# A change to a kernel

A Trainium2 kernel in Tile for eight cores. Each change is traced through the code before it is run; then its result is given, and at the end why.

## The inputs

From the reference program:

~~~python
D_MODEL = 1024
BATCH = 1
SEQ = 512
DEPTH = 2
DEC_BATCH = 1
DEC_SEQ = 256
PAST_LEN = 128
N_META = 16
BLOCK = 128
WINDOW = 128
N_HEADS = 8
N_KV_HEADS = 2
GQA_GROUP = N_HEADS // N_KV_HEADS
HEAD_DIM = 64
Q_DIM = N_HEADS * HEAD_DIM
KV_DIM = N_KV_HEADS * HEAD_DIM
POOL_DIM = D_MODEL // 2
POOL_WINDOWS = (2, 4, 8, 16)
N_POOL_GROUPS = len(POOL_WINDOWS)
POOL_GROUP = POOL_DIM // N_POOL_GROUPS
IN_DIM = Q_DIM + 2 * KV_DIM + POOL_DIM
MIX_DIM = Q_DIM + POOL_DIM
N_FOURIER_GROUPS = 4
FOURIER_GROUP = D_MODEL // N_FOURIER_GROUPS
D_FF = 2816
N_EVEN = (DEPTH + 1) // 2
N_ODD = DEPTH // 2
EPS = 1e-6
NEG_INF = -1e30
kernel_name = "hybrid_bidir_swa_pool_fnet_encoder"
_drawn_inputs = setup_float32
def setup_float32(seed: int = 0) -> dict:
    key = jax.random.key(0)
    ks = jax.random.split(key, 20)
    f32 = jnp.float32
    def nrm(k, shape, scale):
        return jax.random.normal(k, shape, f32) * scale
    def gain(k, shape):
        return 1.0 + 0.02 * jax.random.normal(k, shape, f32)
    return {
        "x_prompt": nrm(ks[0], (BATCH, SEQ, D_MODEL), 1.0),
        "x_sample": nrm(ks[1], (DEC_BATCH, DEC_SEQ, D_MODEL), 1.0),
        "meta_tokens": nrm(ks[2], (N_META, D_MODEL), 1.0),
        "norm_ffn1": gain(ks[3], (DEPTH, D_MODEL)),
        "ffn1_w_gate": nrm(ks[4], (DEPTH, D_MODEL, D_FF), D_MODEL ** -0.5),
        "ffn1_w_up": nrm(ks[5], (DEPTH, D_MODEL, D_FF), D_MODEL ** -0.5),
        "ffn1_w_down": nrm(ks[6], (DEPTH, D_FF, D_MODEL), D_FF ** -0.5),
        "norm_mix": gain(ks[7], (DEPTH, D_MODEL)),
        "w_in_ap": nrm(ks[8], (N_EVEN, D_MODEL, IN_DIM), D_MODEL ** -0.5),
        "attn_sink": nrm(ks[9], (N_EVEN, N_HEADS), 0.5),
        "pool_w": nrm(ks[10], (N_EVEN, N_POOL_GROUPS, POOL_GROUP, POOL_GROUP), POOL_GROUP ** -0.5),
        "pool_scale": gain(ks[11], (N_EVEN, POOL_DIM)),
        "w_out_ap": nrm(ks[12], (N_EVEN, MIX_DIM, D_MODEL), MIX_DIM ** -0.5),
        "w_out_fourier": nrm(ks[13], (N_ODD, D_MODEL, D_MODEL), D_MODEL ** -0.5),
        "norm_ffn2": gain(ks[14], (DEPTH, D_MODEL)),
        "ffn2_w_gate": nrm(ks[15], (DEPTH, D_MODEL, D_FF), D_MODEL ** -0.5),
        "ffn2_w_up": nrm(ks[16], (DEPTH, D_MODEL, D_FF), D_MODEL ** -0.5),
        "ffn2_w_down": nrm(ks[17], (DEPTH, D_FF, D_MODEL), D_FF ** -0.5),
        "norm_final": gain(ks[18], (D_MODEL,)),
    }
def setup_float32(seed=0):
    import zlib
    import numpy as np
    out = dict(_drawn_inputs(seed))
    spreads = {}
    factors = {'norm_ffn1': 5.222,
     'norm_mix': 3.657,
     'attn_sink': 60.352,
     'pool_scale': 5.024,
     'norm_ffn2': 6.078,
     'norm_final': 8.391}
    for name, (base, spread) in spreads.items():
        noise = np.random.default_rng([zlib.crc32(name.encode()), seed]).standard_normal(out[name].shape)
        drawn = base * np.exp(spread * noise) if base else spread * noise
        out[name] = __import__('jax').numpy.asarray(drawn.astype(out[name].dtype))
    for name, factor in factors.items():
        out[name] = (out[name] * factor).astype(out[name].dtype)
    return out
def setup_inputs():
    return {k: jnp.asarray(v).astype(jnp.bfloat16) for k, v in setup_float32(0).items()}
~~~

## The kernel

This version passes the check below. Parts that the changes do not touch are left out, as marked.

~~~python
import math
import ml_dtypes
import numpy as np
import concourse.bass as bass
import concourse.tile as tile
from concourse import mybir
BF = mybir.dt.bfloat16
F32 = mybir.dt.float32
I32 = mybir.dt.int32
AF = mybir.ActivationFunctionType
ALU = mybir.AluOpType
ALL = ("core_a", "core_b", "hbm")
GROUPS = [list(range(8))]
EPS = 1e-6
D = 1024
FF = 352
MT = [(0, 128), (128, 128), (256, 96)]
CH = [
    dict(name="P1", seq=0, pos=0, T=256, tiles=[(0, 128), (128, 128)]),
    dict(name="P2", seq=0, pos=256, T=272, tiles=[(0, 128), (128, 128), (256, 16)]),
    dict(name="S", seq=1, pos=0, T=272, tiles=[(0, 128), (128, 128), (256, 16)]),
]
SEQS = [528, 272]
SEQ_TILES = [[(128 * i, min(128, L - 128 * i)) for i in range((L + 127) // 128)] for L in SEQS]
# ... lines 25 to 39 left out
def _bf(a):
    return np.ascontiguousarray(np.asarray(a, dtype=np.float64).astype(np.float32).astype(ml_dtypes.bfloat16))
def _dft(n, rows, cols, scale, fn):
    k = (np.outer(rows, cols) % n).astype(np.float64)
    return fn(2 * np.pi * k / n) * scale
def _consts():
# ... lines 46 to 51 left out
    c["slopes"] = np.ascontiguousarray(np.tile((2.0 ** -(np.arange(8) + 1.0))[:, None, None], (1, 128, 1)).astype(np.float32))
# ... lines 53 to 57 left out
        nt = len(SEQ_TILES[s])
# ... lines 59 to 63 left out
    nt = sum(len(x) for x in SEQ_TILES)
    pb = np.zeros((8, 128, nt, 144))
    for r in range(8):
        w = (2, 4, 8, 16)[r // 2]
        j = 0
        for s, L in enumerate(SEQS):
            B = np.zeros((L, L))
# ... lines 71 to 82 left out
def kernel(tc, ins, outs):
# ... lines 84 to 86 left out
    def pool(name, bufs, psum=False):
        cm = tc.psum_pool(name=name, bufs=bufs) if psum else tc.sbuf_pool(name=name, bufs=bufs)
        pools.append(cm)
        return cm.__enter__()
    P = pool("persist", 1)
    X = pool("xload", 3)
    W = pool("work", 3)
    W2 = pool("work2", 2)
    PG = pool("pg", 2, True)
    PD = pool("pd", 3, True)
    PM = pool("pm", 1, True)
    def dma(out, in_, eng=None):
        return (eng or nc.sync).dma_start(out=out, in_=in_)
    def load(name, shape, dt, src, eng=None, tag=None):
        t = P.tile(shape, dt, name=name, tag=tag, bufs=3) if tag else P.tile(shape, dt, name=name)
        dma(t[:], src, eng)
        return t
    def x_rows(ch, off, n):
        src = ins["x_prompt"] if ch["seq"] == 0 else ins["x_sample"]
        a = ch["pos"] + off
        parts = []
        if a < 16:
            parts.append((0, 16 - a, ins["meta_tokens"][a:16, :]))
            parts.append((16 - a, n - (16 - a), src[0, 0 : a + n - 16, :]))
        else:
            parts.append((0, n, src[0, a - 16 : a - 16 + n, :]))
        return parts
    xt = {}
    def load_x(ci):
        for ti, (o, n) in enumerate(CH[ci]["tiles"]):
            t = X.tile([128, D], BF, name="xt", tag="xt", bufs=8)
            for p0, pn, src in x_rows(CH[ci], o, n):
                dma(t[p0 : p0 + pn, :], src)
            xt[ci, ti] = t
    wg, wu, wd = {}, {}, {}
    def load_w(f, l, which):
        k = (f, l)
        if which == "g":
            wg[k] = load("wg%d%d" % k, [128, 8, FF], BF, ins["ffn%d_w_gate" % f][l].rearrange("(k p) f -> p k f", p=128), tag="wg")
        elif which == "u":
            wu[k] = load("wu%d%d" % k, [128, 8, FF], BF, ins["ffn%d_w_up" % f][l].rearrange("(k p) f -> p k f", p=128), tag="wu")
        else:
            t = P.tile([128, 3, D], BF, name="wd%d%d" % k, tag="wd", bufs=3)
            src = ins["ffn%d_w_down" % f][l]
            dma(t[:, 0:2, :], src[0:256, :].rearrange("(k p) f -> p k f", p=128))
            dma(t[0:96, 2, :], src[256:352, :])
            wd[k] = t
    ident = P.tile([128, 128], BF, name="ident")
    grow = P.tile([8, 128], BF, name="grow")
    growb = P.tile([9, 128], BF, name="growb")
    gcol = P.tile([128, 17], F32, name="gcol")
    grow1 = P.tile([1, 128], BF, name="grow1")
    gcol1 = P.tile([128, 1], F32, name="gcol1")
    tiny = P.tile([1, 2], F32, name="tiny")
# ... lines 141 to 157 left out
    zeros = P.tile([128, 512], BF, name="zeros")
    nc.vector.memset(zeros[:], 0.0)
    ones = P.tile([128, 1], BF, name="ones")
    nc.vector.memset(ones[:], 1.0)
    hb = [P.tile([128, 8, c["T"] + 4], BF, name="hb" + c["name"]) for c in CH]
    own = [P.tile([128, c["T"] + 4], BF, name="own" + c["name"]) for c in CH]
    send = [P.tile([128, 8, c["T"]], BF, name="send" + c["name"]) for c in CH]
    recv = [P.tile([128, 8, c["T"]], BF, name="recv" + c["name"]) for c in CH]
    h = [P.tile([128, c["T"]], F32, name="h" + c["name"]) for c in CH]
    rbc = [None] * 3
    rtok = [None] * 3
    bg = []
    owner = []
    vt = [P.tile([128, 3], F32, name="v" + c["name"]) for c in CH]
    def drip(n=1):
        for _ in range(min(n, len(bg))):
            bg.pop(0)()
    def flush():
        drip(len(bg))
        del owner[:]
    def merge(old):
        new = bg[:]
        del bg[:]
        while old or new:
            if old:
                bg.append(old.pop(0))
            if new:
                bg.append(new.pop(0))
    def newton(v, r):
        d = {}
        def t(k, dt=F32):
            d[k] = W2.tile([128, 3], dt, name="n" + k, tag="n" + k)
            return d[k]
        def half_step(last):
            def f1():
                y = d["y"]
                nc.vector.tensor_tensor(t("a")[:], y[:], y[:], op=ALU.mult)
            def f2():
                nc.vector.scalar_tensor_tensor(t("b")[:], in0=d["a"][:], scalar=-0.5, in1=v[:], op0=ALU.mult, op1=ALU.mult)
            def f3():
                y = d["y"]
                o = r if last else t("z")
                nc.vector.scalar_tensor_tensor(o[:], in0=d["b"][:], scalar=1.5, in1=y[:], op0=ALU.add, op1=ALU.mult)
                d["y"] = o
            return [f1, f2, f3]
        def g1():
            nc.vector.tensor_single_scalar(t("s", I32)[:], v[:].bitcast(I32), 1, op=ALU.logical_shift_right)
        def g2():
            nc.vector.tensor_scalar(t("y")[:].bitcast(I32), d["s"][:], -1.0, float(0x5F3759DF), op0=ALU.mult, op1=ALU.add)
        return [g1, g2] + half_step(False) + half_step(True)
    def finish_stats(ci):
        owner.append(ci)
        r = W.tile([128, 3], F32, name="rt", tag="rt%d" % ci, bufs=2)
        rh = W.tile([128, 3], BF, name="rh", tag="rh%d" % ci, bufs=2)
        rl = W.tile([128, 3], BF, name="rl", tag="rl%d" % ci, bufs=2)
        rtok[ci] = (r, rh, rl)
        bg.extend(newton(vt[ci], r))
        bg.append(lambda: nc.vector.tensor_copy(rh[:], r[:]))
        bg.append(lambda: nc.vector.tensor_tensor(rl[:], r[:], rh[:], op=ALU.subtract))
    def seed_stats(ci, src):
        bg.append(lambda: nc.vector.tensor_scalar(vt[ci][:], src[:], 1.0 / D, EPS, op0=ALU.mult, op1=ALU.add))
    def prep_gains():
        ps = PM.tile([128, 16], BF, name="psg0", tag="pm")
        nc.tensor.transpose(ps[:, :8], grow[:], ident[:8, :8])
        nc.vector.tensor_copy(gcol[:, :8], ps[:, :8])
    def prep_gains2():
        ps = PM.tile([128, 16], BF, name="psg1", tag="pm")
        nc.tensor.transpose(ps[:, :9], growb[:], ident[:9, :9])
        nc.vector.tensor_copy(gcol[:, 8:17], ps[:, :9])
    sst = [P.tile([128, 3], F32, name="ss" + c["name"]) for c in CH]
    for t in sst:
        nc.vector.memset(t[:], 0.0)
    def pro_square(ci, ti):
        n = CH[ci]["tiles"][ti][1]
        x = xt[ci, ti]
        junk = W2.tile([128, D], BF, name="junk", tag="junk")
        if ci == 2 and ti == 1:
            nc.vector.tensor_tensor_reduce(junk[:n, :], x[:n, :], x[:n, :], 1.0, 0.0, ALU.mult, ALU.add, sst[ci][:n, ti : ti + 1])
        else:
            nc.scalar.activation(junk[:n, :], x[:n, :], AF.Square, accum_out=sst[ci][:n, ti : ti + 1])
    def pro_stats(ci):
        seed_stats(ci, sst[ci])
        finish_stats(ci)
    def pro_transpose(ci, spare=False):
        ch = CH[ci]
        for ti, (o, n) in enumerate(ch["tiles"]):
            x = xt[ci, ti]
            if spare:
                ps = PG.tile([128, 8, 128], BF, name="pst", tag="gu"[ti % 2])
            else:
                ps = PD.tile([128, 8, 128], BF, name="pst", tag="pd")
            for k in range(8):
                nc.tensor.transpose(ps[:, k, :n], x[:n, 128 * k : 128 * k + 128], ident[:n, :n])
            if (ci, ti) != (2, 1):
                nc.vector.tensor_tensor(hb[ci][:, :, o : o + n], ps[:, :, :n], gcol[:, 0:8].unsqueeze(2).broadcast_to([128, 8, n]), op=ALU.mult)
            else:
                for k in range(8):
                    nc.scalar.activation(hb[ci][:, k, o : o + n], ps[:, k, :n], AF.Copy, scale=gcol[:, k : k + 1])
    def pro_resid(ci):
        ch = CH[ci]
        ps2 = PM.tile([128, 512], BF, name="pst2", tag="pm")
        for ti, (o, n) in enumerate(ch["tiles"]):
            nc.tensor.transpose(ps2[:, o : o + n], xt[ci, ti][:n, bass.ds(pid_p * 128, 128)], ident[:n, :n])
        nc.scalar.copy(h[ci][:], ps2[:, : ch["T"]])
    def exchange_rs(ci):
        with tc.collective(replica_groups=GROUPS, shared_outs=[recv[ci][:]], sems=1, stream="c%d" % ci) as cc:
            inc = cc.remote_dma_broadcast_einops(recv[ci][:], send[ci][:], remote_sem=cc.sems[0], rearrange="R p S f -> S p R f")
            cc.wait_inc(cc.sems[0], inc, acquire=[recv[ci][:]])
    def exchange_ag(ci):
        with tc.collective(replica_groups=GROUPS, shared_outs=[hb[ci][:]], sems=1, stream="c%d" % ci) as cc:
            inc = cc.remote_dma_broadcast_einops(hb[ci][:], own[ci][:], remote_sem=cc.sems[0], repeat="R p f -> S p R f")
            cc.wait_inc(cc.sems[0], inc, acquire=[hb[ci][:]])
    relieve = [False]
    def publish1(ci, gain):
        T = CH[ci]["T"]
        sq = W.tile([128, 272], BF, name="sq", tag="sq")
        nc.scalar.activation(sq[:, :T], h[ci][:], AF.Square)
        if relieve[0]:
            nc.scalar.activation(own[ci][:, :T], h[ci][:], AF.Copy, scale=gain)
        else:
            nc.vector.tensor_scalar(own[ci][:, :T], h[ci][:], gain, None, op0=ALU.mult)
        return sq
    def token_sums(tl, sq, dst):
        ps = PM.tile([128, 4], F32, name="pss", tag="pm")
        nt = len(tl)
        full = sum(1 for _, n in tl if n == 128)
        for i, (o, n) in enumerate(tl):
            nc.tensor.matmul(ps[:n, i : i + 1], sq[:, o : o + n], ones[:], start=True, stop=True)
        cp = nc.scalar.copy if relieve[0] else nc.vector.tensor_copy
        cp(dst[:, 0:full], ps[:, :full])
        if full < nt:
            n = tl[-1][1]
            cp(dst[:n, full:nt], ps[:n, full:nt])
    def publish2(ci, sq):
        T = CH[ci]["T"]
        token_sums(CH[ci]["tiles"], sq, own[ci][:, T : T + 4])
        exchange_ag(ci)
    def norm_stats(ci, mix=False):
        T = CH[ci]["T"]
        old = []
        if mix:
            old = bg[:]
            del bg[:]
        else:
            flush()
        sv = W.tile([128, 3], F32, name="nsv", tag="nsv%d" % ci, bufs=2)
        bg.append(lambda: nc.vector.tensor_reduce(sv[:], hb[ci][:, :, T : T + 3].rearrange("p r t -> p t r"), axis=mybir.AxisListType.X, op=ALU.add))
        seed_stats(ci, sv)
        finish_stats(ci)
        merge(old)
    def norm_bc(ci):
        ch = CH[ci]
        if ci in owner:
            flush()
        _, rh, rl = rtok[ci]
        pb = PM.tile([128, 512], F32, name="prb", tag="pm")
        for i, (o, n) in enumerate(ch["tiles"]):
            for j, t in enumerate((rh, rl)):
                nc.tensor.matmul(pb[:, o : o + n], t[:n, i : i + 1].broadcast_to([n, 128]), ident[:n, :n], start=j == 0, stop=j == 1)
        b = W.tile([128, 272], F32, name="rb", tag="rb%d" % ci, bufs=1)
        nc.scalar.copy(b[:, : ch["T"]], pb[:, : ch["T"]])
        rbc[ci] = b
    scl = [0.5] * 3
    def ffn(ci, f, l, late=False, hooks={}, dve_evac=(2, 5), tanh=False):
        scl[ci] = 0.25 if tanh else 0.5
        T = CH[ci]["T"]
        key = (f, l)
        act = W2.tile([128, 3, 272], BF, name="act", tag="act")
        pgs, pus, pds, tg = {}, {}, {}, {}
        def hook(n):
            for fn in hooks.get(n, ()):
                fn()
        def gate(mi):
            m0, mn = MT[mi]
            pgs[mi] = pg = PG.tile([128, 512], F32, name="psg", tag="g")
            for k in range(8):
                nc.tensor.matmul(pg[:mn, :T], wg[key][:, k, m0 : m0 + mn], hb[ci][:, k, :T], start=k == 0, stop=k == 7)
        def up(mi):
            m0, mn = MT[mi]
            pus[mi] = pu = PG.tile([128, 512], F32, name="psu", tag="u")
            for k in range(8):
                nc.tensor.matmul(pu[:mn, :T], wu[key][:, k, m0 : m0 + mn], hb[ci][:, k, :T], start=k == 0, stop=k == 7)
        sg = {}
        def et(mi):
            m0, mn = MT[mi]
            sg[mi] = s = W.tile([128, 272], F32, name="sg", tag="sg")
            t = W.tile([128, 272], F32, name="tg", tag="tg")
            nc.vector.tensor_tensor(t[:mn, :T], pgs[mi][:mn, :T], rbc[ci][:mn, :T], op=ALU.mult)
            drip()
            if tanh:
                tg[mi] = t
                nc.scalar.activation(s[:mn, :T], t[:mn, :T], AF.Tanh, scale=0.5)
            else:
                nc.scalar.activation(s[:mn, :T], t[:mn, :T], AF.Silu)
        def eu(mi):
            m0, mn = MT[mi]
            if tanh:
                u = W.tile([128, 272], F32, name="sg2", tag="sg2")
                nc.vector.scalar_tensor_tensor(u[:mn, :T], in0=sg[mi][:mn, :T], scalar=1.0, in1=tg[mi][:mn, :T], op0=ALU.add, op1=ALU.mult)
                drip()
                sg[mi] = u
            nc.vector.tensor_tensor(act[:mn, mi, :T], pus[mi][:mn, :T], sg[mi][:mn, :T], op=ALU.mult)
            drip()
        def down(m, k0, k1):
            if k0 == 0:
                if m < 3 or m > 4:
                    pds[m] = PD.tile([128, 512], F32, name="psd", tag="pd")
                else:
                    pds[m] = PG.tile([128, 512], F32, name="psd", tag="gu"[m - 3])
            for ki in range(k0, k1):
                kn = MT[ki][1]
                nc.tensor.matmul(pds[m][:, :T], wd[key][:kn, ki, 128 * m : 128 * m + 128], act[:kn, ki, :T], start=ki == 0, stop=ki == 2)
        def evac(m):
            if m in dve_evac:
                nc.vector.tensor_copy(send[ci][:, m, :], pds[m][:, :T])
                drip()
            else:
                nc.scalar.copy(send[ci][:, m, :], pds[m][:, :T])
        gate(0)
        if not late:
            norm_bc(ci)
        hook("g0")
        up(0)
        if late:
            hook("p1")
            gate(1)
            hook("p2")
# ... lines 385 to 418 left out
    def reduce_a(ci):
        T = CH[ci]["T"]
        a = W2.tile([128, 4, 272], BF, name="ra", tag="ra", bufs=1)
        nc.vector.tensor_tensor(a[:, :, :T], recv[ci][:, 0:4, :], recv[ci][:, 4:8, :], op=ALU.add)
        drip()
        b = W2.tile([128, 2, 272], BF, name="rb2", tag="rb2", bufs=1)
        nc.vector.tensor_tensor(b[:, :, :T], a[:, 0:2, :T], a[:, 2:4, :T], op=ALU.add)
        drip()
        half[ci] = b
    def reduce_steps(ci):
        T = CH[ci]["T"]
        st = {}
        def s0():
            st["a"] = a = W2.tile([128, 4, 272], BF, name="ra", tag="ra", bufs=1)
            nc.vector.tensor_tensor(a[:, :, :T], recv[ci][:, 0:4, :], recv[ci][:, 4:8, :], op=ALU.add)
            drip()
        def s1():
            st["b"] = b = W2.tile([128, 2, 272], BF, name="rb2", tag="rb2", bufs=1)
            nc.vector.tensor_tensor(b[:, :, :T], st["a"][:, 0:2, :T], st["a"][:, 2:4, :T], op=ALU.add)
            drip()
        def s2():
            st["c"] = c = W2.tile([128, 272], F32, name="rc", tag="rc", bufs=1)
            nc.vector.tensor_tensor(c[:, :T], st["b"][:, 0, :T], st["b"][:, 1, :T], op=ALU.add)
            drip()
        def s3():
            st["d"] = d = W2.tile([128, 272], F32, name="rd", tag="rd", bufs=1)
            nc.vector.scalar_tensor_tensor(d[:, :T], in0=st["c"][:, :T], scalar=scl[ci], in1=rbc[ci][:, :T], op0=ALU.mult, op1=ALU.mult)
            drip()
        def s4():
            nc.vector.tensor_tensor(h[ci][:], h[ci][:], st["d"][:, :T], op=ALU.add)
            drip()
        return s0, s1, s2, s3, s4
    def reduce_b(ci, kind):
        T = CH[ci]["T"]
        b = half[ci]
        c = W2.tile([128, 272], F32, name="rc", tag="rc", bufs=1)
        nc.vector.tensor_tensor(c[:, :T], b[:, 0, :T], b[:, 1, :T], op=ALU.add)
        drip()
        if kind == "ffn":
            d = W2.tile([128, 272], F32, name="rd", tag="rd", bufs=1)
# ... lines 459 to 465 left out
    w_in = P.tile([128, 8, 256], BF, name="w_in")
    w_o = P.tile([128, 8, 128], BF, name="w_o")
    w_pg = P.tile([128, 4, 128], BF, name="w_pg")
    wpl = P.tile([128, 4, 128], BF, name="wpl")
    wplT = P.tile([128, 4, 128], BF, name="wplT")
    negd = P.tile([128, 384], BF, name="negd")
    bias = P.tile([128, 384], F32, name="abias")
    slp1 = P.tile([128, 1], F32, name="slp1")
    sinkb = P.tile([128, 1], BF, name="sinkb")
    sink = P.tile([128, 1], F32, name="sink")
    poolb = P.tile([128, 8, 144], BF, name="poolb")
    sbufs = [P.tile([128, 385], F32, name="s_%d" % i) for i in range(3)]
# ... lines 478 to 491 left out
    def prep_mixer():
        pg1 = PD.tile([128, 2], BF, name="pg1", tag="pd")
        nc.tensor.transpose(pg1[:, 0:1], grow1[:], ident[:1, :1])
        nc.vector.tensor_copy(gcol1[:], pg1[:, 0:1])
        nc.vector.tensor_scalar(bias[:], negd[:], slp1[:], None, op0=ALU.mult)
        nc.vector.tensor_scalar(sink[:], sinkb[:], -1.0, None, op0=ALU.mult)
        for s in sbufs:
            nc.vector.tensor_copy(s[:, 384:385], sink[:])
        pt = PD.tile([128, 4, 128], BF, name="wplT", tag="pd")
        for g in range(4):
            nc.tensor.transpose(pt[:, g, :], wpl[:, g, :], ident[:])
        nc.vector.tensor_tensor(wplT[:], pt[:], gcol[:, G_PS : G_PS + 4].unsqueeze(2).broadcast_to([128, 4, 128]), op=ALU.mult)
    def prep_mixer2():
        for hf in range(2):
            pw = PD.tile([128, 4, 128], F32, name="pwc", tag="pd")
            for q in range(4):
                r = 4 * hf + q
                nc.tensor.matmul(pw[64:128, q, :], wplT[:, r // 2, 64 * (r % 2) : 64 * (r % 2) + 64], w_pg[:, r // 2, :], start=True, stop=True)
            nc.scalar.copy(w_o[64:128, 4 * hf : 4 * hf + 4, :], pw[64:128])
    qT = [P.tile([64, L], BF, name="qT%d" % s) for s, L in enumerate(SEQS)]
    kT = [P.tile([64, L], BF, name="kT%d" % s) for s, L in enumerate(SEQS)]
    vu = [[P.tile([128, 128], BF, name="vu%d_%d" % (s, i)) for i in range(len(SEQ_TILES[s]))] for s in range(2)]
    mixT = [P.tile([128, c["T"]], BF, name="mixT" + c["name"]) for c in CH]
    def in_proj(ci):
# ... lines 516 to 518 left out
        def qk():
            st["pq"] = pq = PD.tile([128, 512], F32, name="pqk", tag="pd")
            for k in range(8):
                nc.tensor.matmul(pq[:, :T], w_in[:, k, 0:128], hb[ci][:, k, :T], start=k == 0, stop=k == 7)
        def v(i):
            o, n = ch["tiles"][i]
            st["v", i] = pv = PD.tile([128, 512], F32, name="pvu", tag="pd")
            for k in range(8):
                nc.tensor.matmul(pv[:n, :128], hb[ci][:, k, o : o + n], w_in[:, k, 128:256], start=k == 0, stop=k == 7)
        def ve(i):
            o, n = ch["tiles"][i]
            nc.scalar.activation(vu[s][(pos + o) // 128][:n, :], st["v", i][:n, :128], AF.Copy, scale=rtok[ci][0][:n, i : i + 1])
        def qke():
            pq = st["pq"]
            nc.vector.scalar_tensor_tensor(qT[s][:, pos : pos + T], in0=pq[0:64, :T], scalar=-0.125, in1=rbc[ci][0:64, :T], op0=ALU.mult, op1=ALU.mult)
            drip()
            nc.vector.tensor_tensor(kT[s][:, pos : pos + T], pq[64:128, :T], rbc[ci][64:128, :T], op=ALU.mult)
            drip()
        return qk, v, ve, qke
    class Attn:
        def __init__(self, s, i):
            self.s, self.i = s, i
            L = SEQS[s]
            self.q0, self.qn = SEQ_TILES[s][i]
            self.k0, self.k1 = max(0, self.q0 - 128), min(L, self.q0 + 256)
            self.kn = self.k1 - self.k0
            self.lo = 384 - self.kn
            self.kts = [j for j in range(len(SEQ_TILES[s])) if self.k0 <= SEQ_TILES[s][j][0] < self.k1]
        def score_pe(self):
            s, qn = self.s, self.qn
            self.ps = PG.tile([128, 512], F32, name="pqk2", tag="g")
            nc.tensor.matmul(self.ps[:qn, : self.kn], qT[s][:, self.q0 : self.q0 + qn], kT[s][:, self.k0 : self.k1], start=True, stop=True)
        def score(self, sb):
            qn, lo = self.qn, self.lo
            c0 = self.k0 - (self.q0 - 128)
            m = W.tile([128, 1], F32, name="am", tag="am")
            nc.vector.tensor_tensor_reduce(sb[:qn, lo:384], self.ps[:qn, : self.kn], bias[:qn, c0 : c0 + self.kn], 1.0, sink[:qn, :], ALU.add, ALU.min, m[:qn, :])
            drip()
            self.pe = W.tile([128, 385], BF, name="ape", tag="ape")
            self.den = W.tile([128, 1], F32, name="aden", tag="aden")
            nc.scalar.activation(self.pe[:qn, lo:385], sb[:qn, lo:385], AF.Exp, bias=m[:qn, :], scale=-1.0, accum_out=self.den[:qn, :])
        def normalize(self):
            qn, lo = self.qn, self.lo
            rec = W.tile([128, 1], F32, name="arec", tag="arec")
            nc.vector.reciprocal(rec[:qn, :], self.den[:qn, :])
            drip()
            self.pn = W.tile([128, 384], BF, name="apn", tag="apn")
            nc.vector.tensor_scalar(self.pn[:qn, lo:384], self.pe[:qn, lo:384], rec[:qn, :], None, op0=ALU.mult)
            drip()
        def flip(self):
            s, qn = self.s, self.qn
            pt = PM.tile([128, 3, 128], BF, name="apt", tag="pm")
            self.pT = W.tile([128, 3, 128], BF, name="apT", tag="apT")
            for a, j in enumerate(self.kts):
                ko, kk = SEQ_TILES[s][j]
                c = self.lo + ko - self.k0
                nc.tensor.transpose(pt[:kk, a, :qn], self.pn[:qn, c : c + kk], ident[:qn, :qn])
            nf = sum(1 for j in self.kts if SEQ_TILES[s][j][1] == 128)
            if nf:
                nc.scalar.copy(self.pT[:, :nf, :qn], pt[:, :nf, :qn])
            if nf < len(self.kts):
                kk = SEQ_TILES[s][self.kts[-1]][1]
                nc.scalar.copy(self.pT[:kk, nf, :qn], pt[:kk, nf, :qn])
        def mix(self):
            s, i, qn, q0 = self.s, self.i, self.qn, self.q0
            self.po = po = PG.tile([128, 512], F32, name="apo", tag="u")
            base = 0 if s == 0 else len(SEQ_TILES[0])
            srcs = [(i, 8, 0, qn)]
            if i > 0:
                srcs.append((i - 1, 136, 0, min(8, qn)))
            if i + 1 < len(SEQ_TILES[s]):
                srcs.append((i + 1, 0, qn - 8, 8))
            for a, (j, b0, o0, w) in enumerate(srcs):
                kk = SEQ_TILES[s][j][1]
# ... lines 593 to 596 left out
        def put(self):
            ci = 2 if self.s else (0 if self.i < 2 else 1)
            q0 = self.q0 - CH[ci]["pos"]
            nc.scalar.copy(mixT[ci][:, q0 : q0 + self.qn], self.po[:, : self.qn])
    def mix_ag(ci):
        with tc.collective(replica_groups=GROUPS, shared_outs=[recv[ci][:]], sems=1, stream="c%d" % ci) as cc:
            inc = cc.remote_dma_broadcast_einops(recv[ci][:], mixT[ci][:], remote_sem=cc.sems[0], repeat="R p f -> S p R f")
            cc.wait_inc(cc.sems[0], inc, acquire=[recv[ci][:]])
    def out_proj(ci):
        T = CH[ci]["T"]
        pf = PD.tile([128, 512], F32, name="pso", tag="pd")
        for r in range(8):
            nc.tensor.matmul(pf[:, :T], w_o[:, r, :], recv[ci][:, r, :], start=r == 0, stop=r == 7)
        nc.vector.tensor_tensor(h[ci][:], h[ci][:], pf[:, :T], op=ALU.add)
        drip()
    wf = P.tile([128, 8, 128], BF, name="wf")
    dftf = P.tile([128, 2, 2, 256], BF, name="dftf")
    dftl = [P.tile([128, len(SEQ_TILES[s]), 2, L], BF, name="dftl%d" % s) for s, L in enumerate(SEQS)]
    wcs = P.tile([128, 8, 256], BF, name="wcs")
    ftok = [[P.tile([128, 256], BF, name="ft%d_%d" % (s, i)) for i in range(len(SEQ_TILES[s]))] for s in range(2)]
    def gate_tile(t):
        v = t[:].rearrange("p a b -> p (a b)") if len(t.shape) == 3 else t[:].rearrange("p a b c -> p (a b c)")
        nc.vector.memset(v[0:1, 0:1], 0.0)
    def load_wf():
        gate_tile(wf)
        gate_tile(dftf)
        dma(wf[:], ins["w_out_fourier"][0].rearrange("(k p) f -> p k f", p=128))
        dma(dftf[:], cst["dftf"][:, :, :, :])
    def load_dft(s):
        gate_tile(dftl[s])
        dma(dftl[s][:], cst["dftl%d" % s][:, :, :, :])
    def prep_fourier(cs, m):
        wv = wf[:].rearrange("p (g k) f -> p g k f", k=2)
        ov = wcs[:].rearrange("p (g m) f -> p g m f", m=2)
        pw = PD.tile([128, 4, 128], F32, name="pwf", tag="pd")
        for k in range(2):
            nc.tensor.matmul(pw[:], dftf[:, cs, k, 128 * m : 128 * m + 128], wv[:, :, k, :], start=k == 0, stop=k == 1)
        nc.scalar.copy(ov[:, :, m, 128 * cs : 128 * cs + 128], pw[:])
    def fourier1(ci):
        ch = CH[ci]
        s, pos = ch["seq"], ch["pos"]
        flush()
        for i, (o, n) in enumerate(ch["tiles"]):
            pf = PG.tile([128, 512], F32, name="pf1", tag="g" if i % 2 else "u")
            for k in range(8):
                nc.tensor.matmul(pf[:n, :256], hb[ci][:, k, o : o + n], wcs[:, k, :], start=k == 0, stop=k == 7)
            nc.scalar.activation(ftok[s][(pos + o) // 128][:n, :], pf[:n, :256], AF.Copy, scale=rtok[ci][0][:n, i : i + 1])
    def fourier2(ci):
        ch = CH[ci]
        T, s, pos = ch["T"], ch["seq"], ch["pos"]
        pf = PD.tile([128, 512], F32, name="pf2", tag="pd")
        nt = len(SEQ_TILES[s])
        for i, (o, n) in enumerate(SEQ_TILES[s]):
            for cs in range(2):
                nc.tensor.matmul(pf[:, :T], ftok[s][i][:n, 128 * cs : 128 * cs + 128], dftl[s][:n, i, cs, pos : pos + T], start=i == 0 and cs == 0, stop=i == nt - 1 and cs == 1)
        nc.vector.tensor_tensor(h[ci][:], h[ci][:], pf[:, :T], op=ALU.add)
    fins = [[(16, 128), (144, 112)], [(0, 128), (128, 128), (256, 16)], [(16, 128), (144, 128)]]
    finw = [260, 388, 276]
    fin = [P.tile([128, w], BF, name="fin%d" % i) for i, w in enumerate(finw)]
    finall = [hb[0], P.tile([128, 8, finw[1]], BF, name="fina1"), hb[2]]
    def fin_init():
        for ci in range(3):
            nc.gpsimd.memset(fin[ci][:], 0.0)
    def fin_pub(ci, sq):
        tl = fins[ci]
        nt = len(tl)
        pt = PD.tile([128, 512], BF, name="pft", tag="pd")
        for i, (o, n) in enumerate(tl):
            nc.tensor.transpose(pt[:n, 128 * i : 128 * i + 128], own[ci][:, o : o + n], ident[:])
        full = sum(1 for _, n in tl if n == 128)
        nc.scalar.copy(fin[ci][:, : 128 * full], pt[:, : 128 * full])
        if full < nt:
            n = tl[-1][1]
            nc.scalar.copy(fin[ci][:n, 128 * full : 128 * nt], pt[:n, 128 * full : 128 * nt])
        token_sums(tl, sq, fin[ci][:, 128 * nt : 128 * nt + 4])
        with tc.collective(replica_groups=GROUPS, shared_outs=[finall[ci][:]], sems=1, stream="c%d" % ci) as cc:
            inc = cc.remote_dma_broadcast_einops(finall[ci][:], fin[ci][:], remote_sem=cc.sems[0], repeat="R p f -> S p R f")
            cc.wait_inc(cc.sems[0], inc, acquire=[finall[ci][:]])
    identf = P.tile([128, 128], F32, name="identf")
    gfin = P.tile([128, 128], BF, name="gfin")
    facc = P.tile([128, 2], F32, name="facc")
    def fin_init2():
        nc.vector.memset(facc[:], 0.0)
        nc.vector.memset(gfin[0:1, 0:1], 0.0)
        dma(gfin[:], ins["norm_final"][:].rearrange("(o p) -> o p", o=1).broadcast_to([128, 128]))
        nc.scalar.copy(identf[:], ident[:])
    halves = [fins[0][0], fins[0][1]]
    FW = 130
    def flat(t, a, n, w):
        return t[:].rearrange("p a b -> p (a b)")[:, a : a + n * w].rearrange("p (a b) -> p a b", a=n)
    hs = [flat(send[0], 0, 8, 128), flat(send[0], 1024, 8, 112)]
    hr = [flat(recv[0], 0, 8, 128), flat(recv[0], 1024, 8, 112)]
    hf = [fin[0][:, 0:FW], fin[0][:, FW : 2 * FW]]
    ha = [flat(hb[0], 0, 8, FW), flat(hb[0], 8 * FW, 8, FW)]
    ptl = {}
    def ffn_last(f, l, hooks):
        ci = 0
        T = CH[ci]["T"]
        c0 = halves[0][0]
        key = (f, l)
        act = W2.tile([128, 3, 272], BF, name="act", tag="act")
        pgs, pus, sg = {}, {}, {}
        def hook(n):
            for fn in hooks.get(n, ()):
                fn()
        def proj(w, mi, tag, d):
            m0, mn = MT[mi]
            d[mi] = p = PG.tile([128, 512], F32, name="psl", tag=tag)
            for k in range(8):
                nc.tensor.matmul(p[:mn, c0:T], w[key][:, k, m0 : m0 + mn], hb[ci][:, k, c0:T], start=k == 0, stop=k == 7)
        def et(mi):
            mn = MT[mi][1]
            s = W.tile([128, 272], F32, name="sg", tag="sg")
            t = W.tile([128, 272], F32, name="tg", tag="tg")
            nc.vector.tensor_tensor(t[:mn, c0:T], pgs[mi][:mn, c0:T], rbc[ci][:mn, c0:T], op=ALU.mult)
            drip()
            nc.scalar.activation(s[:mn, c0:T], t[:mn, c0:T], AF.Silu)
            sg[mi] = s
        def es(mi):
            mn = MT[mi][1]
            u = W.tile([128, 272], F32, name="sg2", tag="sg2")
            nc.vector.scalar_tensor_tensor(u[:mn, c0:T], in0=sg[mi][:mn, c0:T], scalar=0.5, in1=rbc[ci][:mn, c0:T], op0=ALU.mult, op1=ALU.mult)
            drip()
            sg[mi] = u
        def eu(mi):
            mn = MT[mi][1]
            nc.vector.tensor_tensor(act[:mn, mi, c0:T], pus[mi][:mn, c0:T], sg[mi][:mn, c0:T], op=ALU.mult)
            drip()
        def down(p, q, a, k0, k1):
            o, n = halves[a]
            for j in range(4):
                m = 4 * q + j
                for ki in range(k0, k1):
                    kn = MT[ki][1]
                    nc.tensor.matmul(p[:, j, :n], wd[key][:kn, ki, 128 * m : 128 * m + 128], act[:kn, ki, o : o + n], start=ki == 0 and j == 0, stop=ki == 2 and j == 3)
        def evac(p, q, a):
            n = halves[a][1]
            (nc.vector.tensor_copy if q else nc.scalar.copy)(hs[a][:, 4 * q : 4 * q + 4, :], p[:, :, :n])
        proj(wg, 0, "g", pgs)
        norm_bc(ci)
        hook("g0")
        proj(wu, 0, "u", pus)
        et(0)
        es(0)
        eu(0)
        proj(wg, 1, "g", pgs)
        hook("m0")
        proj(wu, 1, "u", pus)
        et(1)
        hook("u1")
        es(1)
        eu(1)
        hook("m1")
        proj(wg, 2, "g", pgs)
        et(2)
        hook("e2")
        es(2)
        hook("g2")
        proj(wu, 2, "u", pus)
        eu(2)
        hook("m2")
        pd = {(0, q): PD.tile([128, 4, 128], F32, name="pdl", tag="pd") for q in range(2)}
        down(pd[0, 0], 0, 0, 0, 2)
        down(pd[0, 1], 1, 0, 0, 2)
        for a in range(2):
            if a:
                pd[1, 0] = PD.tile([128, 4, 128], F32, name="pdl", tag="pd")
                pd[1, 1] = PG.tile([128, 4, 128], F32, name="pdl", tag="g")
            for q in range(2):
                down(pd[a, q], q, a, 0 if a else 2, 3)
                evac(pd[a, q], q, a)
            with tc.collective(replica_groups=GROUPS, shared_outs=[hr[a]], sems=1, stream="c%d" % (2 * a)) as cc:
                inc = cc.remote_dma_broadcast_einops(hr[a], hs[a], remote_sem=cc.sems[0], rearrange="R p S f -> S p R f")
                cc.wait_inc(cc.sems[0], inc, acquire=[hr[a]])
            hook("d%d" % a)
        for a in range(2):
            o, n = halves[a]
            ptl[a] = PG.tile([128, 512], F32, name="ptl", tag="u")
            nc.tensor.matmul(ptl[a][:n, :128], h[0][:, o : o + n], identf[:], start=True, stop=False)
    def fin_half(a):
        o, n = halves[a]
        pt = ptl[a]
        for r in range(8):
            nc.tensor.matmul(pt[:n, :128], hr[a][:, r, :], ident[:], start=False, stop=r == 7)
        j = W2.tile([128, D], BF, name="junk", tag="junk")
        nc.scalar.activation(j[:n, :128], pt[:n, :128], AF.Square, accum_out=facc[:n, a : a + 1])
        nc.vector.tensor_tensor(hf[a][:n, 0:128], pt[:n, :128], gfin[:n, :], op=ALU.mult)
        nc.vector.tensor_copy(hf[a][:, 128:129], facc[:, a : a + 1])
        with tc.collective(replica_groups=GROUPS, shared_outs=[ha[a]], sems=1, stream="c%d" % (2 * a)) as cc:
            inc = cc.remote_dma_broadcast_einops(ha[a], hf[a], remote_sem=cc.sems[0], repeat="R p f -> S p R f")
            cc.wait_inc(cc.sems[0], inc, acquire=[ha[a]])
    def out_half(a):
        o, n = halves[a]
        sv = W.tile([128, 1], F32, name="hsv", tag="hsv%d" % a, bufs=1)
        vv = W.tile([128, 1], F32, name="hvv", tag="hvv%d" % a, bufs=1)
        rt = W.tile([128, 1], F32, name="hrt", tag="hrt%d" % a, bufs=1)
        r = W.tile([128, 1], F32, name="hr", tag="hr%d" % a, bufs=1)
        nc.vector.tensor_reduce(sv[:], ha[a][:, :, 128:129].rearrange("p r t -> p t r"), axis=mybir.AxisListType.X, op=ALU.add)
        nc.vector.tensor_scalar(vv[:], sv[:], 1.0 / D, EPS, op0=ALU.mult, op1=ALU.add)
        nc.scalar.activation(rt[:], vv[:], AF.Sqrt)
        nc.vector.reciprocal(r[:], rt[:])
        ot = X.tile([128, D], BF, name="ot", tag="xt", bufs=8)
        dst = ot[:n].rearrange("p (r f) -> p r f", r=8)
        src = ha[a][:n, :, 0:128]
        nc.scalar.activation(dst[:, 6:8], src[:, 6:8], AF.Copy, scale=r[:n])
        nc.vector.tensor_scalar(dst[:, 0:6], src[:, 0:6], r[:n], None, op0=ALU.mult)
        dma(outs[0][0, o - 16 : o - 16 + n, :], ot[:n])
    def fin_stats(ci, last=False):
        nt = len(fins[ci])
        r = W.tile([128, 3], F32, name="rf", tag="rf%d" % ci, bufs=1)
        sv = W.tile([128, 3], F32, name="fsv", tag="fsv%d" % ci, bufs=1)
        rtok[ci] = (r, None, None)
        flush()
        part = finall[ci][:, :, 128 * nt : 128 * nt + nt]
        bg.append(lambda: nc.vector.tensor_reduce(sv[:, :nt], part.rearrange("p r t -> p t r"), axis=mybir.AxisListType.X, op=ALU.add))
        if last:
            bg.append(lambda: nc.vector.tensor_scalar(vt[ci][:, :nt], sv[:, :nt], 1.0 / D, EPS, op0=ALU.mult, op1=ALU.add))
            rt = W.tile([128, 3], F32, name="frt", tag="frt%d" % ci, bufs=1)
            bg.append(lambda: nc.scalar.activation(rt[:, :nt], vt[ci][:, :nt], AF.Sqrt))
            bg.append(lambda: nc.vector.reciprocal(r[:, :nt], rt[:, :nt]))
        else:
            bg.append(lambda: nc.vector.tensor_scalar(vt[ci][:, :nt], sv[:, :nt], 1.0 / D, EPS, op0=ALU.mult, op1=ALU.add))
            bg.extend(newton(vt[ci], r))
    def fin_out(ci, engs):
        flush()
        for i, (o, n) in enumerate(fins[ci]):
            ot = X.tile([128, D], BF, name="ot", tag="xt", bufs=8)
            dst = ot[:n].rearrange("p (r f) -> p r f", r=8)
            src = finall[ci][:n, :, 128 * i : 128 * i + 128]
            sc = rtok[ci][0][:n, i : i + 1]
            if engs[i] == "v":
                nc.vector.tensor_scalar(dst, src, sc, None, op0=ALU.mult)
            elif engs[i] == "s":
                nc.scalar.activation(dst[:, 5:8], src[:, 5:8], AF.Copy, scale=sc)
                nc.vector.tensor_scalar(dst[:, 0:5], src[:, 0:5], sc, None, op0=ALU.mult)
            else:
                nc.scalar.activation(dst, src, AF.Copy, scale=sc)
            a0 = CH[ci]["pos"] + o - 16
            dma(outs[CH[ci]["seq"]][0, a0 : a0 + n, :], ot[:n])
    def pub(ci, kind, gain):
        st = {}
        def b():
            reduce_b(ci, "ffn" if kind == "fin" else kind)
        def c():
            st["sq"] = publish1(ci, gain)
        def d():
            publish2(ci, st["sq"])
        def e():
            fin_pub(ci, st["sq"])
        return (lambda: reduce_a(ci)), b, c, (e if kind == "fin" else d)
    def col(i):
        return gcol[:, i : i + 1]
    def later(f, l, q):
        def go():
# ... lines 851 to 853 left out
            tile_ = P.tile([128, w, D if q == "d" else FF], BF, name="%s%d%d" % (t, f, l), tag=t, bufs=3)
# ... lines 855 to 865 left out
    def steady(prev, kind, gain, nxt, load=(), extra={}):
        hk = {}
        if prev is not None:
            a, b, c, d = pub(prev, kind, gain)
            hk = {"u1": [a] + list(load), "g2": [b], "m2": [c], "d1": [d]}
        if nxt is not None:
            hk["u0"] = [lambda: norm_stats(nxt)]
        for k, v in extra.items():
            hk[k] = hk.get(k, []) + v
        return hk
    def table(fn):
        nc.scalar.activation(tiny[:, 1:2], tiny[:, 0:1], fn)
    def warm(n):
        ps = PM.tile([128, 512], F32, name="pwarm", tag="pm")
        for _ in range(n):
            nc.tensor.matmul(ps[:], zeros[:, 0:128], zeros[:], start=True, stop=True)
    A = [Attn(0, i) for i in range(5)] + [Attn(1, i) for i in range(3)]
    turn = {t: k for k, t in enumerate((5, 6, 7, 4, 3, 2, 1, 0))}
    def seq(*fns):
        def go():
            for f in fns:
                f()
        return go
    def S(t):
        return lambda: A[t].score(sbufs[turn[t] % 3])
    def K(t):
        return lambda: A[t].score_pe()
    def Z(t):
        return lambda: A[t].normalize()
    def F(t):
        return lambda: A[t].flip()
    def N(t):
        return seq(A[t].normalize, A[t].flip)
    def hot(n):
        def go():
            for _ in range(n):
                ps = PD.tile([128, 512], F32, name="phot", tag="pd")
                nc.tensor.matmul(ps[:], zeros[:, 0:128], zeros[:], start=True, stop=True)
        return go
    def M(t):
        return lambda: A[t].mix()
    def U(t):
        return lambda: A[t].put()
    def NS(ci):
        return lambda: norm_stats(ci)
    def NB(ci):
        return lambda: norm_bc(ci)
    def MA(ci):
        return lambda: mix_ag(ci)
    def mixed(ci, first, gain):
        st = {}
        def c():
            st["sq"] = publish1(ci, gain)
        return (lambda: first(ci)), c, (lambda: publish2(ci, st["sq"]))
    def early(prev, kind, gain, extra={}, last="g2"):
        a, b, c, d = pub(prev, kind, gain)
        hk = {"u0": [a], "m0": [b], "u1": [c], last: [d]}
        for k, v in extra.items():
            hk[k] = hk.get(k, []) + v
        return hk
    def run():
# ... lines 927 to 946 left out
        for q in (3, 4, 7):
            hk["d%d" % q] = [lambda: drip(2)]
        ffn(1, 1, 0, late=True, hooks=hk)
        fin_init()
# ... lines 951 to 957 left out
        ffn(0, 1, 0, tanh=True, dve_evac=(), hooks={
            "g0": [qk, NB(2), qke], "u0": vs + [K(5), a], "m0": [S(5), K(6), b],
            "u1": [Z(5), S(6), c, load_wf], "m1": [F(5), K(7), Z(6), S(7)],
            "g2": [F(6), M(5), U(5), d, Z(7)], "m2": [M(6), U(6), F(7)],
            "d1": [M(7), U(7), MA(2)], "d2": [NS(1), drip], "d3": [lambda: drip(2)], "d4": [lambda: drip(2), prep_mixer2],
            "d5": [lambda: drip(2)], "d6": [lambda: drip(2)]})
        a, b, c, d = pub(0, "ffn", col(G_MIX[0]))
        qk1, v1, ve1, qke1 = ip[1]
# ... lines 966 to 984 left out
        Z(3)()
        hot(2)()
        M(4)()
        U(4)()
        F(3)()
        b()
        c()
        hot(2)()
        M(3)()
        U(3)()
        norm_stats(2)
        d()
        hot(2)()
        qk0, v0, ve0, qke0 = ip[0]
        vs0 = [f for i in range(2) for f in (lambda i=i: v0(i), lambda i=i: ve0(i))]
        ffn(2, 2, 0, late=True, tanh=True, dve_evac=(), hooks={
            "g0": [lambda: norm_stats(0, mix=True)], "u0": [qk0], "m0": [NB(0), qke0] + vs0 + [K(2)], "u1": [S(2)],
            "m1": [K(1), S(1), Z(2)],
            "g2": [F(2), K(0), S(0), Z(1)], "m2": [M(2), U(2), MA(1), F(1), Z(0)],
            "d1": [M(1), U(1), F(0)], "d3": [M(0), U(0), MA(0)], "d6": [o[1], oc[1]], "d7": [od[1]]})
        relieve[0] = False
        table(AF.Silu)
        prep_fourier(*pieces[0])
        prep_fourier(*pieces[1])
# ... lines 1009 to 1014 left out
        od[0]()
        flush()
        prep_fourier(*pieces[3])
        b()
        c()
        ffn(1, 2, 0, late=True, hooks={
            "u1": [d, later(1, 1, "g"), later(1, 1, "u")], "m1": [NS(0)]})
        ffn(0, 2, 0, hooks=steady(1, "ffn", gcol1[:], 2, load=[later(1, 1, "d"), later(2, 1, "g")]))
        ffn(2, 1, 1, hooks=steady(0, "ffn", gcol1[:], 1, load=[later(2, 1, "u")]))
        ffn(1, 1, 1, hooks=steady(2, "ffn", col(G_MIX[1]), 0, load=[lambda: load_dft(1), later(2, 1, "d")]))
        f2, fc, fd = zip(*[mixed(c, fourier2, col(G_F2[1])) for c in range(3)])
        ffn(0, 1, 1, hooks=early(1, "ffn", col(G_MIX[1]), extra={
            "g0": [NS(2)], "u1": [lambda: load_dft(0)], "m1": [lambda: fourier1(2)], "m2": [f2[2], fc[2]],
            "d0": [fd[2]], "d3": [NS(1)]}))
        fourier1(1)
        norm_stats(2)
        a, b, c, d = pub(0, "ffn", col(G_MIX[1]))
        ffn(2, 2, 1, late=True, hooks={
            "g0": [a, b, c, fin_init2], "u0": [d], "g2": [NS(0)], "m2": [lambda: fourier1(0)],
            "d1": [f2[1], fc[1]], "d3": [f2[0], fd[1]], "d5": [fc[0]]})
        fd[0]()
        norm_stats(1)
        hot(4)()
        a, b, c, d = pub(2, "fin", col(G_FIN))
        ffn(1, 2, 1, late=True, hooks={"p1": [flush], "p2": [a], "u0": [b], "m0": [c], "u1": [NS(0)], "d0": [d]})
        r0, r1, r2, r3, r4 = reduce_steps(1)
        a, b, c, e = pub(1, "fin", col(G_FIN))
        ffn_last(2, 1, {
            "m0": [lambda: fin_stats(2)], "u1": [r0], "m1": [r1], "e2": [r2], "m2": [r3, r4, c],
            "d1": [e, lambda: fin_out(2, "vv"), lambda: table(AF.Sqrt)]})
        hot(3)()
        fin_half(0)
        fin_half(1)
        fin_stats(1, last=True)
        fin_out(1, "vvv")
        out_half(0)
        out_half(1)
    ET = mybir.EngineType
    with tc.manual_schedule(engines={ET.PE, ET.Activation, ET.DVE}):
        run()
    for cm in reversed(pools):
        cm.__exit__(None, None, None)
~~~

## The check

Each version is built for the chip and then run in the instruction-level simulator with its race detector on. The run must end, and the outputs must be finite and agree with the reference within bounds. A version can fail by a data race, a semaphore race, a deadlock, NaN or inf, wrong values, a read of memory that it has not written, or a refusal by the build. The simulator fills memory that was never written with NaN and refuses most reads of bytes that still belong to an earlier tile. Tile gives a tile its slot at its first write; tiles of one tag take their slots in the order in which the code first writes them, while other ready work may be reordered; a deadlock over slots is found when the kernel is built. The race detector takes semaphore waits and drains, with what follows from them, as order. Queue order serves between TensorE's matmuls and transposes, except in the row-tile case below; on another engine it does not order a compute instruction's write after an earlier compute instruction's read, whatever the distance. It also counts as data races, when nothing orders them, two engines on one PSUM bank and 32-partition quadrant, reads included; two matmuls from different row tiles of one tiling mode into one bank and quadrant; and two Pool instructions in which different Q7 cores both read or both write the same 16 partitions, the cores being counted from each operand's start partition. A wait on an engine's compute instruction covers its earlier compute instructions. Most reads of SBUF or PSUM bytes last written under another tensor's name are refused, padding included.

## Change 1, to the kernel above

~~~diff
--- before.py
+++ after.py
@@ -280,11 +280,12 @@
     def token_sums(tl, sq, dst):
         ps = PM.tile([128, 4], F32, name="pss", tag="pm")
         nt = len(tl)
-        full = sum(1 for _, n in tl if n == 128)
+        n0 = tl[0][1]
+        full = sum(1 for _, n in tl if n == n0)
         for i, (o, n) in enumerate(tl):
             nc.tensor.matmul(ps[:n, i : i + 1], sq[:, o : o + n], ones[:], start=True, stop=True)
         cp = nc.scalar.copy if relieve[0] else nc.vector.tensor_copy
-        cp(dst[:, 0:full], ps[:, :full])
+        cp(dst[:n0, 0:full], ps[:n0, :full])
         if full < nt:
             n = tl[-1][1]
             cp(dst[:n, full:nt], ps[:n, full:nt])
@@ -650,7 +651,7 @@
             for cs in range(2):
                 nc.tensor.matmul(pf[:, :T], ftok[s][i][:n, 128 * cs : 128 * cs + 128], dftl[s][:n, i, cs, pos : pos + T], start=i == 0 and cs == 0, stop=i == nt - 1 and cs == 1)
         nc.vector.tensor_tensor(h[ci][:], h[ci][:], pf[:, :T], op=ALU.add)
-    fins = [[(16, 128), (144, 112)], [(0, 128), (128, 128), (256, 16)], [(16, 128), (144, 128)]]
+    fins = [[(16, 128), (144, 112)], [(0, 91), (91, 91), (182, 90)], [(16, 128), (144, 128)]]
     finw = [260, 388, 276]
     fin = [P.tile([128, w], BF, name="fin%d" % i) for i, w in enumerate(finw)]
     finall = [hb[0], P.tile([128, 8, finw[1]], BF, name="fina1"), hb[2]]
@@ -663,15 +664,16 @@
         pt = PD.tile([128, 512], BF, name="pft", tag="pd")
         for i, (o, n) in enumerate(tl):
             nc.tensor.transpose(pt[:n, 128 * i : 128 * i + 128], own[ci][:, o : o + n], ident[:])
-        full = sum(1 for _, n in tl if n == 128)
-        nc.scalar.copy(fin[ci][:, : 128 * full], pt[:, : 128 * full])
+        n0 = tl[0][1]
+        full = sum(1 for _, n in tl if n == n0)
+        nc.scalar.copy(fin[ci][:n0, : 128 * full], pt[:n0, : 128 * full])
         if full < nt:
             n = tl[-1][1]
             nc.scalar.copy(fin[ci][:n, 128 * full : 128 * nt], pt[:n, 128 * full : 128 * nt])
         token_sums(tl, sq, fin[ci][:, 128 * nt : 128 * nt + 4])
-        with tc.collective(replica_groups=GROUPS, shared_outs=[finall[ci][:]], sems=1, stream="c%d" % ci) as cc:
-            inc = cc.remote_dma_broadcast_einops(finall[ci][:], fin[ci][:], remote_sem=cc.sems[0], repeat="R p f -> S p R f")
-            cc.wait_inc(cc.sems[0], inc, acquire=[finall[ci][:]])
+        with tc.collective(replica_groups=GROUPS, shared_outs=[finall[ci][:n0]], sems=1, stream="c%d" % ci) as cc:
+            inc = cc.remote_dma_broadcast_einops(finall[ci][:n0], fin[ci][:n0], remote_sem=cc.sems[0], repeat="R p f -> S p R f")
+            cc.wait_inc(cc.sems[0], inc, acquire=[finall[ci][:n0]])
     identf = P.tile([128, 128], F32, name="identf")
     gfin = P.tile([128, 128], BF, name="gfin")
     facc = P.tile([128, 2], F32, name="facc")
@@ -737,6 +739,7 @@
         hook("g0")
         proj(wu, 0, "u", pus)
         et(0)
+        hook("x0")
         es(0)
         eu(0)
         proj(wg, 1, "g", pgs)
@@ -1040,9 +1043,10 @@
         r0, r1, r2, r3, r4 = reduce_steps(1)
         a, b, c, e = pub(1, "fin", col(G_FIN))
         ffn_last(2, 1, {
-            "m0": [lambda: fin_stats(2)], "u1": [r0], "m1": [r1], "e2": [r2], "m2": [r3, r4, c],
-            "d1": [e, lambda: fin_out(2, "vv"), lambda: table(AF.Sqrt)]})
-        hot(3)()
+            "g0": [lambda: fin_stats(2), lambda: drip(4)], "x0": [lambda: drip(4)], "m0": [flush],
+            "u1": [r0, lambda: fin_out(2, "aa")], "m1": [r1], "e2": [r2], "m2": [r3, r4],
+            "d0": [c], "d1": [e, lambda: table(AF.Sqrt)]})
+        hot(2)()
         fin_half(0)
         fin_half(1)
         fin_stats(1, last=True)
~~~

### Trace

1. The diff, hunk by hunk.
 - `token_sums`: `full` now counts tiles equal to `n0 = tl[0][1]`, and the copy into `dst` covers `n0` partitions, not 128. Buffer `ps` is in `PM`, tag "pm".
 - `fins[1]` becomes (0, 91), (91, 91), (182, 90).
 - `fin_pub`: the first copy is cut to `[:n0]`, and the collective sends `fin[ci][:n0]` to `finall[ci][:n0]`.
 - `ffn_last`: a new hook point "x0" between `et(0)` and `es(0)`.
 - The last hook table: `fin_stats(2)` moves from "m0" to "g0" with drips; `fin_out(2, "aa")` moves to "u1" and entirely to ScalarE; `c` moves from "m2" to "d0".
 - `hot(3)` becomes `hot(2)`, one PE matmul and one "pd" tile fewer.

2. `token_sums` for the ordinary callers. `publish2` passes `CH[ci]["tiles"]`, whose first tile is always 128. For P2, n0 = 128, full = 2, nt = 3: columns 0 and 1 on 128 partitions, column 2 on 16. For P1, full = nt = 2. These match the former counts, so the `own` columns are unchanged.

3. `token_sums` for the new `fins[1]`: n0 = 91, full = 2, nt = 3. The matmuls write `ps[:91, 0]`, `ps[:91, 1]`, `ps[:90, 2]`. The copies read `ps[:91, :2]` and `ps[:90, 2:3]`. Had the copy kept 128 partitions it would have met unwritten PSUM, but `[:n0]` stops at 91. `sq` is sliced at 0:91, 91:182, 182:272; `sq` is written over 272 columns by `publish1`. All reads here are written.

4. `fin_pub(1)`. The transposes take `own[1][:, 0:91]`, `[:, 91:182]`, `[:, 182:272]` and write `pt[:91, 0:128]`, `pt[:91, 128:256]`, `pt[:90, 256:384]`. Does the odd start 91 break alignment? It is 182 bytes into the row, a multiple of the two-byte element, which the Trainium skill's SBUF page gives as the rule for a bf16 operand. Each transpose output has 128 columns, an even run at a 256-byte offset, so pairs of slots are aligned words. The copies then read 91 partitions of columns 0:256 and 90 of 256:384.

5. Source bytes of the send. `fin[1]` is 388 columns wide; `fin_init` does `nc.gpsimd.memset(fin[ci][:], 0.0)`. Row 90 of columns 256:384 and 386, and column 387, hold zeros. The send reads `fin[1][:91]`, all of it written. For `fin_pub(2)`, n0 = 128, so `[:n0]` is the whole tile as before. Whether the einops broadcast has a rule on a 91-partition operand is not stated in the printed lines.

6. Destination bytes and their readers. `finall[1]` is a tile of its own: `P.tile([128, 8, finw[1]], BF, name="fina1")`, not an alias of `hb[1]`. The printed writer of it is the collective in `fin_pub(1)`, formerly over 128 partitions, now over `finall[ci][:n0]`, partitions 0 to 90. `fin_init` memsets `fin`, not `finall`; `fin_init2` sets `facc`, one element of `gfin`, and `identf`.

7. Which reads of `finall[1]` remain wide? `fin_out` reads `finall[ci][:n, ...]` with n = 91, 91, 90: inside. `fin_stats` forms `part = finall[ci][:, :, 128 * nt : 128 * nt + nt]`, that is `[:, :, 384:387]` on all 128 partitions, and runs `nc.vector.tensor_reduce(sv[:, :nt], part.rearrange("p r t -> p t r"), ...)`. `run` calls `fin_stats(1, last=True)` after `fin_half(1)`. So VectorE reads partitions 91 to 127, eight ranks by three columns, 24 elements on each of 37 partitions, that no printed line writes. The parts of `run` left out could hold a memset of `fina1`, but the former full-width collective gave no need for one and the diff adds none.

8. What follows from that read. The unwritten bytes, rows 91 to 127, are NaN fill. `fin_out` takes `rtok[ci][0][:n, i : i + 1]`, at most 91 rows, so no such row reaches an output. Outputs alone would look finite, yet the reduction itself reads memory never written.

9. Output rows for core 1's chunk: a0 = 256 + o − 16 gives 240, 331 and 422, ending at 512. The rows tile 240:512 with no gap, and `fin_half` covers the rest, so the indices are sound.

10. `fin_stats(2)` at "g0". Its collective is issued in hook "d0" of `ffn(1, 2, 1)`, so it precedes in program order, and `wait_inc` acquires `finall[2]`, which is `hb[2]` over 128 partitions. `bg` gets one reduce, one scale and eight Newton steps, ten in all. `drip(4)` leaves 6, the drip in `et(0)` leaves 5, "x0" leaves 1, and the drip in `es(0)` leaves 0. `flush` at "m0" finds nothing, and `fin_out` flushes again before reading `r`. Every step is emitted before its reader.

11. `fin_out(2, "aa")`. Both letters miss "v" and "s", so `nc.scalar.activation(dst, src, AF.Copy, scale=sc)` runs with an SBUF [n, 1] scale, legal on ScalarE. The `ot` tiles use tag "xt" with 8 slots, whose earlier readers finished long before.

12. `c` at "d0". `r3` and `r4` at "m2" update `h[1]` on VectorE first; `publish1(1)` then squares it and writes `own[1]`; `e` at "d1" reads `st["sq"]`. Define-before-use holds. `fin_half` reads `h[0]` through `ptl`, untouched. The shorter `hot(2)` removes a matmul on `zeros` that nobody reads.

13. Weighing. The schedule moves order themselves correctly and the 91-row tiling is consistent in the transposes, sums, copies and output rows. The fault is the full-partition reduction in `fin_stats(1, last=True)` over a tile now filled only to partition 90, and it is met on every schedule. The 91-partition remote send is a lesser doubt. The forecast is a refusal for a read of never-written memory.

Verdict before the run: it reads memory that it has not written, or goes out of bounds (chance of passing: 7 in 100).

### Result

The version read memory that it had not written, or went out of bounds.

~~~text
concourse.bass_interp.WorkerFailure: Worker process crashed during simulation: 2 (exit code 1), 4 (exit code 1), 5 (exit code 1), 6 (exit code 1), 7 (exit code 1), 8 (exit code 1)
Worker 2 raised RuntimeError: Attempt to read data for sbuf tensor fina1_232 (id: 92) accessed memory that's partially uninitialized
(The other workers' errors are in this exception's `raised`, and on stderr.)
~~~

## Trying a fix

Step 7 found this fault. The message's `fina1_232` is the tile behind `finall[1]`, and the partly uninitialized read is the `tensor_reduce` of `fin_stats(1, last=True)`. The repair tried here keeps that reduction, and every step that reads `sv` after it, inside the 91 partitions that were sent.

~~~diff
--- before.py
+++ after.py
@@ -811,13 +811,14 @@
         rtok[ci] = (r, None, None)
         flush()
-        part = finall[ci][:, :, 128 * nt : 128 * nt + nt]
-        bg.append(lambda: nc.vector.tensor_reduce(sv[:, :nt], part.rearrange("p r t -> p t r"), axis=mybir.AxisListType.X, op=ALU.add))
+        n0 = fins[ci][0][1]
+        part = finall[ci][:n0, :, 128 * nt : 128 * nt + nt]
+        bg.append(lambda: nc.vector.tensor_reduce(sv[:n0, :nt], part.rearrange("p r t -> p t r"), axis=mybir.AxisListType.X, op=ALU.add))
         if last:
-            bg.append(lambda: nc.vector.tensor_scalar(vt[ci][:, :nt], sv[:, :nt], 1.0 / D, EPS, op0=ALU.mult, op1=ALU.add))
+            bg.append(lambda: nc.vector.tensor_scalar(vt[ci][:n0, :nt], sv[:n0, :nt], 1.0 / D, EPS, op0=ALU.mult, op1=ALU.add))
             rt = W.tile([128, 3], F32, name="frt", tag="frt%d" % ci, bufs=1)
-            bg.append(lambda: nc.scalar.activation(rt[:, :nt], vt[ci][:, :nt], AF.Sqrt))
-            bg.append(lambda: nc.vector.reciprocal(r[:, :nt], rt[:, :nt]))
+            bg.append(lambda: nc.scalar.activation(rt[:n0, :nt], vt[ci][:n0, :nt], AF.Sqrt))
+            bg.append(lambda: nc.vector.reciprocal(r[:n0, :nt], rt[:n0, :nt]))
         else:
-            bg.append(lambda: nc.vector.tensor_scalar(vt[ci][:, :nt], sv[:, :nt], 1.0 / D, EPS, op0=ALU.mult, op1=ALU.add))
+            bg.append(lambda: nc.vector.tensor_scalar(vt[ci][:n0, :nt], sv[:n0, :nt], 1.0 / D, EPS, op0=ALU.mult, op1=ALU.add))
             bg.extend(newton(vt[ci], r))
     def fin_out(ci, engs):
~~~

The reduction now reads partitions 0 to 90, all filled by the collective; row 90 of the third column comes from the memset and stays finite through EPS. The scale, Sqrt and reciprocal read only rows written just before, and `fin_out` needs at most 91. For `fin_stats(2)` the bound is 128, so nothing changes there. No tile or count is added. What remains is a fault in `fin_out(1, "vvv")` or in the end of the run that the refusal hid, which looks unlikely. Chance of passing: 90 in 100.

The patched version passed the check.

The run confirms that no read of unwritten bytes is left once `part` and the steps behind it stop at `n0`; the patched version was not run on a chip. It cures the fault: the reduction of rows 91 to 127 is gone, not hidden. It gives up nothing of the change and adds no order. The cut in the `else` branch, where `n0` is 128, changes nothing and no run tested it alone.

## Why change 1 failed

The rule, from the message and the check: a VectorE read of SBUF bytes that were never written is refused, even if no output depends on it. Before the change the send covered all 128 partitions, from a `fin[1]` that `fin_init` had zeroed, so the full-height reader met written bytes.

On a chip only the checker objects: the free-axis reduction keeps each partition apart, as the VectorE page says of its lanes, and `fin_out` reads at most 91 rows of `r`, so stale rows reach no output (not run).

The trace in hindsight. The forecast was right. Steps 6, 7 and 8 decided it; step 7 holds, step 8 holds in that the reduction itself reads memory never written, and step 6 holds in what it says of `finall[1]`.

Two steps carry slips. Step 9 writes "core 1's chunk" for chunk 1 of `CH`, and names `fin_half` for the other output rows, which `out_half` stores. Step 6 says that `fin_init2` sets one element of `gfin`, though its `dma` then fills the whole tile; that does not touch `finall[1]`.

Step 7 left open an unseen memset of `fina1` in the omitted part of `run`; the message rules out one that covers the rows read. Step 5's doubt about a 91-partition broadcast is settled for the build and simulator: the patched version still sends 91 partitions and passed.

To carry over. When a change narrows the partitions that a collective or copy writes into a tile, follow every reader of that tile, statistics columns included, and check that each slice reads only partitions that are still written, by that operation or by another.
